# A change to a kernel

A Trainium2 kernel in Tile for eight cores. Each change is traced through the code before it is run; then its result is given, and at the end why.

## The inputs

From the reference program:

~~~python
D_MODEL = 1024
BATCH = 1
SEQ = 512
DEPTH = 2
N_META = 16
BLOCK_Q = 128
MIX_WIDTH = D_MODEL // 2
V_HEAD_DIM = 64
MLA_HEADS = MIX_WIDTH // V_HEAD_DIM
QK_NOPE_DIM = 64
QK_ROPE_DIM = 32
QK_HEAD_DIM = QK_NOPE_DIM + QK_ROPE_DIM
Q_LORA_RANK = 3 * D_MODEL // 8
KV_LORA_RANK = D_MODEL // 4
ROPE_BASE = 10000.0
CONV_WIDTH = MIX_WIDTH
CONV_K = 3
S5_WIDTH = MIX_WIDTH
S5_GROUP = 16
S5_GROUPS = S5_WIDTH // S5_GROUP
S5_STATE = 64
N_BRANCH = 3
D_FF = 128 * ((8 * D_MODEL // 3 + 127) // 128)
ALPHA = (2.0 * DEPTH) ** 0.25
BETA = (8.0 * DEPTH) ** -0.25
LN_EPS = 1e-5
RMS_EPS = 1e-6
IN_SPLITS = (Q_LORA_RANK, KV_LORA_RANK, QK_ROPE_DIM, CONV_WIDTH, CONV_WIDTH, CONV_WIDTH, S5_WIDTH, N_BRANCH * D_MODEL)
D_IN = sum(IN_SPLITS)
kernel_name = "hybrid_mla_shortconv_s5_deepnorm_macaron"
~~~

The reference program's inputs, by name, type and shape, before any split over the cores:

~~~text
x: bfloat16 [1, 512, 1024]
meta: bfloat16 [16, 1024]
ffn1_w_gate: bfloat16 [2, 1024, 2816]
ffn1_w_up: bfloat16 [2, 1024, 2816]
ffn1_w_down: bfloat16 [2, 2816, 1024]
ln1_g: bfloat16 [2, 1024]
ln1_b: bfloat16 [2, 1024]
w_in: bfloat16 [2, 1024, 5792]
mla_q_norm_g: bfloat16 [2, 384]
mla_w_uq: bfloat16 [2, 384, 768]
mla_kv_norm_g: bfloat16 [2, 256]
mla_w_ukv: bfloat16 [2, 256, 1024]
mla_w_o: bfloat16 [2, 512, 1024]
conv_w: bfloat16 [2, 3, 512]
conv_b: bfloat16 [2, 512]
conv_w_out: bfloat16 [2, 512, 1024]
s5_a_re: bfloat16 [2, 32, 64]
s5_a_im: bfloat16 [2, 32, 64]
s5_log_dt: bfloat16 [2, 32]
s5_b_re: bfloat16 [2, 32, 64, 16]
s5_b_im: bfloat16 [2, 32, 64, 16]
s5_c_re: bfloat16 [2, 32, 16, 64]
s5_c_im: bfloat16 [2, 32, 16, 64]
s5_d: bfloat16 [2, 32, 16]
s5_w_glu: bfloat16 [2, 512, 512]
s5_b_glu: bfloat16 [2, 512]
s5_w_out: bfloat16 [2, 512, 1024]
w_o: bfloat16 [2, 1024, 1024]
ln2_g: bfloat16 [2, 1024]
ln2_b: bfloat16 [2, 1024]
ffn2_w_gate: bfloat16 [2, 1024, 2816]
ffn2_w_up: bfloat16 [2, 1024, 2816]
ffn2_w_down: bfloat16 [2, 2816, 1024]
ln3_g: bfloat16 [2, 1024]
ln3_b: bfloat16 [2, 1024]
~~~

## The kernel

This version passes the check below. Parts that the changes do not touch are left out, as marked.

~~~python
import math
import numpy as np
import ml_dtypes
from concourse import mybir
import concourse.bass as bass
G = [list(range(8))]
ACT = mybir.ActivationFunctionType
OP = mybir.AluOpType
BF = mybir.dt.bfloat16
F32 = mybir.dt.float32
I32 = mybir.dt.int32
T, H, S, NT, F = 528, 264, 8, 33, 8
QB = 88
ALPHA = math.sqrt(2.0)
PI = math.pi
TURN = 6.283185
MAGIC = 1.5 * 2.0 ** 23
def input_shard_spec():
    a = ("core_a", "core_b", "hbm")
    col = (None, None, a)
    row = (None, a, None)
    return {
# ... lines 23 to 37 left out
    tq = np.ones((128, T), np.float32)
# ... lines 39 to 60 left out
def kernel(tc, ins, outs):
    nc = tc.nc
    V, A, P, PE, SP = nc.vector, nc.scalar, nc.gpsimd, nc.tensor, nc.sync
    from contextlib import ExitStack
    es = ExitStack()
    with es:
# ... lines 67 to 70 left out
        sp = es.enter_context(tc.sbuf_pool(name="sp", bufs=2))
        pp = es.enter_context(tc.psum_pool(name="pp", bufs=2))
        ps1 = es.enter_context(tc.psum_pool(name="ps1", bufs=4))
        def pair():
            return pp.tile([128, 2, 512], F32, name="pair", tag="pair")
        def single(shape=(128, 512), dt=F32):
            return ps1.tile(list(shape), dt, name="single", tag="single")
        k_id, k_cst, k_f32 = _consts()
        ident = cp.tile([128, 128], BF, name="ident")[:]
        SP.dma_start(out=ident, in_=nc.inline_tensor(k_id, name="kident")[:, :])
        cst = cp.tile([128, 128 + QB + 2], BF, name="cst")
        sel, mask, selr = cst[:, 0:128], cst[:, 128:128 + QB], cst[:, 128 + QB:130 + QB]
        tqd = cp.tile([128, T + 256], F32, name="tqd")
        tq, dup, identf = tqd[:, 0:T], tqd[:, T:T + 128], tqd[:, T + 128:T + 256]
        m8 = [cp.tile([128, 8, H], BF, name="m8%d" % h) for h in range(2)]
        xg = [[cp.tile([128, 8, H], BF, name="xg%d%d" % (h, i)) for i in range(2)] for h in range(2)]
        rv = [cp.tile([128, 8, H], BF, name="rv%d" % h) for h in range(2)]
        cg = [cp.tile([128, 6, H], BF, name="cg%d" % h) for h in range(2)]
        eb = [cp.tile([128, 16, H], BF, name="eb%d" % h) for h in range(2)]
# ... lines 90 to 99 left out
        def nxt():
            nsem[0] += 1
            return cc.sems[nsem[0] - 1]
        def reduce_scatter(h, i):
            s = nxt()
            inc = cc.remote_dma_broadcast_einops(rv[h][:], m8[h][:], remote_sem=s,
                                                 rearrange="R p S f -> S p R f")
            cc.wait_inc(s, inc, acquire=[rv[h][:]])
        def gather(dst, src, pat, **sizes):
            s = nxt()
            inc = cc.remote_dma_broadcast_einops(dst, src, remote_sem=s, repeat=pat, sizes=sizes or None)
            cc.wait_inc(s, inc, acquire=[dst])
        def tmp2(tag):
            t = sp.tile([128, 2, 2, H], BF, name="t" + tag, tag=tag, bufs=1)
            return t[:].rearrange("p a b t -> p (a b t)")
        def tmp3(tag):
            t = sp.tile([128, 3, H], F32, name="t" + tag, tag=tag, bufs=1)
            return t[:].rearrange("p a t -> p (a t)").bitcast(BF)[:, 0:1024]
# ... lines 118 to 123 left out
        def load_block(i):
            t0, n, r = blocks[i]
            src = ins["meta"][:, :] if r is None else ins["x"][0, r:r + n, :]
            SP.dma_start(out=xr[i][0:n, :], in_=src)
# ... lines 128 to 131 left out
        W = [dict(), dict()]
        gates = cp.tile([1, 64], BF, name="gates")
        hist = []
        def paced(out, in_):
            if len(hist) > 1:
                n = len(hist)
                SP.dma_start(out=gates[0:1, n % 64:n % 64 + 1], in_=hist[-2])
            SP.dma_start(out=out, in_=in_)
            v = out[0:1] if len(out.shape) == 2 else out[0:1, 0]
            hist.append(v[0:1, 0:1])
        def load_ffn_paced(l, nm):
            alloc_ffn(l, nm)
            wg, wu, wd = W[l][nm]
            for t, n in ((wg, "_w_gate"), (wu, "_w_up")):
                src = ins[nm + n][l].rearrange("(k p) c -> p k c", p=128)
                for k in range(0, 8, 4):
                    paced(t[:, k:k + 4], src[:, k:k + 4])
            d = ins[nm + "_w_down"][l]
            for k in range(2):
                paced(wd[:, k], d[128 * k:128 * k + 128])
            paced(wd[0:96, 2], d[256:352])
        def alloc_ffn(l, nm):
            wg = ffp.tile([128, 8, 352], BF, name="wg", tag="wg")
            wu = ffp.tile([128, 8, 352], BF, name="wu", tag="wu")
            wd = ffp.tile([128, 3, 1024], BF, name="wd", tag="wd")
            W[l][nm] = (wg, wu, wd)
        def load_gate(l, nm):
            alloc_ffn(l, nm)
            SP.dma_start(out=W[l][nm][0][:], in_=ins[nm + "_w_gate"][l].rearrange("(k p) c -> p k c", p=128))
        def load_up(l, nm):
            SP.dma_start(out=W[l][nm][1][:], in_=ins[nm + "_w_up"][l].rearrange("(k p) c -> p k c", p=128))
        def load_ffn(l, nm):
            load_gate(l, nm)
            load_up(l, nm)
        def load_down(l, nm):
            wd = W[l][nm][2]
            d = ins[nm + "_w_down"][l]
            SP.dma_start(out=wd[:, 0:2, :], in_=d[0:256].rearrange("(k p) c -> p k c", p=128))
            SP.dma_start(out=wd[0:96, 2, :], in_=d[256:352])
        def load_win(l):
            w = wp.tile([128, 8, 768], BF, name="win", tag="win")
            src = ins["w_in"][l].rearrange("(k p) c -> p k c", p=128)
            P.memset(w[:, :, 80:96], 0.0)
            paced(w[:, :, 0:48], src[:, :, bass.ds(pid * 48, 48)])
            paced(w[:, :, 48:80], src[:, :, bass.ds(pid * 32 + 384, 32)])
            paced(w[:, :, 96:128], src[:, :, 640:672])
            for j, off in enumerate((672 + 512, 672 + 1536, 672, 672 + 1024)):
                paced(w[:, :, 128 + 64 * j:192 + 64 * j],
                             src[:, :, bass.ds(pid * 64 + off, 64)])
            for i in range(3):
                paced(w[:, :, 384 + 128 * i:512 + 128 * i],
                             src[:, :, bass.ds(pid * 128 + 2720 + 1024 * i, 128)])
            W[l]["in"] = w
        def prep_mix(l):
            uq = W[l]["uq"]
            P.tensor_scalar(uq[:, :, 96:112], uq[:, :, 80:96], -1.0, 0.0, OP.mult, OP.add)
            P.tensor_copy(uq[:, :, 112:128], uq[:, :, 64:80])
        def load_mix(l):
            d = W[l]
            uq = wp.tile([128, 3, 128], BF, name="uq", tag="uq")
            wkv = wp.tile([128, 2, 128], BF, name="wkv", tag="wkv")
            wout = wp.tile([128, 3, 4, 128], BF, name="wout", tag="wout")
            glu = wp.tile([128, 4, 128], BF, name="glu", tag="glu")
            wo = wp.tile([128, 1024], BF, name="wo", tag="wo")
            def rows(dst, name, k):
                src = ins[name][l].rearrange("(r k j) c -> k r j c", r=8, k=k)
                for i in range(k):
                    SP.dma_start(out=dst[:, i], in_=src[i])
# ... lines 200 to 208 left out
        lnraw = cp.tile([96, 128], BF, name="lnraw")
        prm = cp.tile([128, 3, 4], BF, name="prm")
        braw = cp.tile([128, 2, 4, 16], BF, name="braw")
        craw = cp.tile([128, 2, 2, 64], BF, name="craw")
        sm = cp.tile([128, 2, 8], BF, name="sm")
# ... lines 214 to 230 left out
        cw = cp.tile([64, 6], BF, name="cw")
        SP.dma_start(out=cw[:], in_=ins["conv_w"].rearrange("l k c -> c (l k)"))
        SP.dma_start(out=sm[0:64, :, 3:4], in_=ins["conv_b"].rearrange("l c -> c l").unsqueeze(2))
        SP.dma_start(out=sm[64:128, :, 4:5], in_=ins["s5_b_glu"].rearrange("l c -> c l").unsqueeze(2))
        SP.dma_start(out=sm[64:128, :, 5:6], in_=ins["s5_d"].rearrange("l g h -> (g h) l").unsqueeze(2))
        SP.dma_start(out=sm[0:48, :, 6:7], in_=ins["mla_q_norm_g"].rearrange("l c -> c l").unsqueeze(2))
        SP.dma_start(out=sm[48:80, :, 6:7], in_=ins["mla_kv_norm_g"].rearrange("l c -> c l").unsqueeze(2))
        load_win(0)
        SP.dma_start(out=cst[:], in_=nc.inline_tensor(k_cst, name="kcst")[:, :])
# ... lines 240 to 243 left out
        def transpose_block(i):
            t0, n, r = blocks[i]
            h, t0 = divmod(t0, H)
            ps = single((128, 8, 128), BF)
            for f in range(8):
                PE.transpose(ps[:, f, 0:n], xr[i][0:n, f * 128:f * 128 + 128], idn[i])
            (V.tensor_copy if i % 2 else A.copy)(xg[h][1][:, :, t0:t0 + n], ps[:, :, 0:n])
        for i in (1, 0, 2):
            transpose_block(i)
        xown = [None, None]
        def own0(h):
            xo = xp.tile([128, 8, NT], F32, name="xr%d" % h, tag="xr%d" % h)
            V.tensor_copy(xo[:], xg[h][1][:, :, bass.ds(pidv * NT, NT)])
            xown[h] = xo
        ones = cp.tile([128, 128], BF, name="ones")
        P.memset(ones[:], 1.0 / 1024)
        lnp = cp.tile([128, 6, 2, 8], BF, name="lnp")
        lnE = cp.tile([128, 6, 2, 8, NT], BF, name="lnE")
        def prep_ln():
            ps = single((128, 1024), BF)
            PE.transpose(ps[:, 0:96], lnraw[:, :], ident[0:96, 0:96])
            V.tensor_copy(lnp[:].rearrange("p a l f -> p (a l f)"), ps[:, 0:96])
            for a in range(6):
                P.tensor_copy(lnE[:, a].rearrange("p l f t -> p (l f) t"),
                              lnp[:, a].rearrange("p l f -> p (l f)").unsqueeze(2).broadcast_to([128, 16, NT]))
        smf = cp.tile([128, 2, 8], F32, name="smf")
        tabC = cp.tile([128, 4, T], BF, name="tabC")
        tabS = cp.tile([128, 4, T], BF, name="tabS")
        mag = cp.tile([128, 4], F32, name="mag")
        BT = cp.tile([128, 8, 128], BF, name="BT")
        CT = cp.tile([128, 8, 128], BF, name="CT")
        CTn = cp.tile([128, 4, 128], BF, name="CTn")
        Dm = cp.tile([128, 2, 128], BF, name="Dm")
        bgl = cp.tile([128, 2], F32, name="bgl")
        th = cp.tile([128, 4], F32, name="th")
        posi, pos = tmp2("z1").bitcast(I32), tmp2("z0").bitcast(F32)
        def phases(l):
            if l == 0:
                P.iota(posi, pattern=[[1, T]], base=0, channel_multiplier=0)
                P.tensor_copy(pos, posi)
            E = P if l else V
            ars = []
            for j, tag in enumerate(("pr", "qr", "bs", "z1")):
                i, ph = 2 * l + j // 2, (0.25, 0.0)[j % 2]
                ar = tmp2(tag).bitcast(F32)
                if l:
                    an = tabS[:, 2:4].rearrange("p a t -> p (a t)").bitcast(F32)
                else:
                    an = sp.tile([128, 3, H], F32, name="an", tag="gt1", bufs=1)[:].rearrange("p a t -> p (a t)")[:, 0:T]
                E.tensor_scalar(ar, pos, th[:, i:i + 1], ph, OP.mult, OP.add)
                E.tensor_scalar(an, ar, MAGIC, -MAGIC, OP.add, OP.add)
                E.tensor_sub(ar, ar, an)
                ars.append(ar)
            return ars
        def tables(l, ars):
            for j, ar in enumerate(ars):
                A.activation((tabC, tabS)[j % 2][:, 2 * l + j // 2, :], ar, ACT.Sin, scale=TURN)
        def transpose8(src, dst):
            ps = single((128, 8, 128), BF)
            sv = src.rearrange("p l t c x -> p (l t c) x")
            for i in range(8):
                PE.transpose(ps[:, i, :], sv[:, i, :], ident)
            V.tensor_copy(dst[:], ps[:])
        def prep_small():
            P.tensor_copy(smf[:], sm[:])
            P.tensor_copy(smf[0:64, :, 0:3], cw[:].rearrange("p (l k) -> p l k", l=2))
            P.tensor_scalar(bgl[:], smf[:, :, 4], 0.5, 0.0, OP.mult, OP.add)
            for l in range(2):
                P.tensor_scalar(Dm[:, l], ident, smf[:, l, 5:6], 0.0, OP.mult, OP.add)
        def prep_s5():
            pf = cp.tile([128, 3, 4], F32, name="pf")
            V.tensor_copy(pf[:], prm[:])
            are, aim = pf[:, 0, :], pf[:, 1, :]
            def t4(nm):
                return cp.tile([128, 4], F32, name=nm)
# ... lines 319 to 324 left out
            nn = cp.tile([128, 2, 4], F32, name="nn")
            V.tensor_scalar(th[:], th[:], 1 / (2 * PI), None, OP.mult)
            V.tensor_scalar(nn[:, 0], th[:], MAGIC, -MAGIC, OP.add, OP.add)
            V.tensor_sub(th[:], th[:], nn[:, 0])
            sc = cp.tile([128, 2, 4], F32, name="sc")
            V.tensor_scalar(sc[:, 0], th[:], 0.25, None, OP.add)
            V.tensor_copy(sc[:, 1], th[:])
            V.tensor_scalar(nn[:], sc[:], MAGIC, -MAGIC, OP.add, OP.add)
            V.tensor_sub(sc[:], sc[:], nn[:])
            yield
            ars = phases(0)
            yield
            A.activation(sc[:], sc[:], ACT.Sin, scale=TURN)
            tables(0, ars)
            yield
            X = tmp3("gt0").rearrange("p (l t c x) -> p l t c x", l=2, t=2, c=2)
            Y = tmp3("gt1").rearrange("p (l t c x) -> p l t c x", l=2, t=2, c=2)
# ... lines 342 to 362 left out
            b1 = cp.tile([128, 4, 16], F32, name="b1")
            b2 = cp.tile([128, 4, 16], F32, name="b2")
            bb = cp.tile([128, 2, 2, 2, 16], F32, name="bb")
# ... lines 366 to 382 left out
            mk = cp.tile([128, 4], F32, name="mk")
# ... lines 384 to 394 left out
            def __init__(self, h):
                self.h = h
            def rhs(self, f):
                return xg[self.h][1][:, f]
            def out(self, ap):
                return ap
        class XG:
            def __init__(self, t):
                self.t = t
            def rhs(self, f):
                return self.t[:, :, f * NT:f * NT + NT]
            def out(self, ap):
                return ap.rearrange("p (s t) -> p s t", s=8)
        xcur = [X0(0), X0(1)]
        xlow = [None, None]
        def evac_rows(h, mm, scale, on_dve=False):
            for j in range(4):
                ps = pair()
                for i in range(2):
                    mm(2 * j + i, ps[:, i, 0:H])
                o = m8[h][:].rearrange("p s (f t) -> p f s t", f=8)[:, 2 * j:2 * j + 2]
                src = ps[:, :, 0:H].rearrange("p f (s t) -> p f s t", s=8)
                if on_dve:
                    for i in range(2):
                        V.tensor_scalar(o[:, i], src[:, i], scale, None, OP.mult)
                else:
                    A.activation(o, src, ACT.Copy, scale=scale)
                yield
        def ffn(l, nm, h, ri, on_dve=False):
            wg, wu, wd = W[l][nm]
            x = xcur[h]
            hs = sp.tile([128, 3, H], BF, name="hs", tag="hs")
            for m in range(3):
                n = 128 if m < 2 else 96
                pg, pu = single(), single()
                t = sp.tile([128, H], F32, name="ft", tag="ft")
                for ps, w in ((pg, wg), (pu, wu)):
                    for f in range(8):
                        PE.matmul(x.out(ps[0:n, 0:H]), w[:, f, m * 128:m * 128 + n], x.rhs(f),
                                  start=f == 0, stop=f == 7)
                    if ps is pg:
                        A.activation(t[0:n], ps[0:n, 0:H], ACT.Tanh, scale=0.5)
                        yield
                V.scalar_tensor_tensor(t[0:n], t[0:n], 1.0, pg[0:n, 0:H], OP.add, OP.mult)
                V.tensor_mul(hs[0:n, m], t[0:n], pu[0:n, 0:H])
                yield
            def mm(f, out):
                for k in range(3):
                    n = 128 if k < 2 else 96
                    PE.matmul(out, wd[0:n, k, f * 128:f * 128 + 128], hs[0:n, k],
                              start=k == 0, stop=k == 2)
            yield from evac_rows(h, mm, 0.25, on_dve)
            reduce_scatter(h, ri)
        def rsqrt(v, n, p, tag):
            yi = sp.tile([128, n], I32, name="rq" + tag, tag="rq" + tag)
            y = yi[0:p].bitcast(F32)
            V.tensor_scalar(yi[0:p], v.bitcast(I32), 1, None, OP.logical_shift_right)
            V.tensor_scalar(yi[0:p], yi[0:p], -1.0, 1597463007.0, OP.mult, OP.add)
            t = sp.tile([128, n], F32, name="rt" + tag, tag="rt" + tag)
            V.tensor_mul(t[0:p], y, v)
            V.tensor_mul(t[0:p], t[0:p], y)
            V.scalar_tensor_tensor(t[0:p], t[0:p], -10.0 / 3.0, t[0:p], OP.add, OP.mult)
            V.scalar_tensor_tensor(y, t[0:p], 5.0, y, OP.add, OP.mult)
            return y
        def layer_norm(l, i, h, last=False):
            pz = single()
            for r in range(8):
                PE.matmul(pz[:, 0:H], ident, rv[h][:, r], start=r == 0, stop=r == 7)
            z = sp.tile([128, 8, NT], F32, name="lnz", tag="lnz")
            V.scalar_tensor_tensor(z[:].rearrange("p f t -> p (f t)"), xown[h][:].rearrange("p f t -> p (f t)"),
                                   ALPHA, pz[:, 0:H], OP.mult, OP.add)
            zz = sp.tile([128, 8, 2, NT], BF, name="zz", tag="zz")
            A.activation(zz[:, :, 1], z[:], ACT.Square)
            V.tensor_copy(zz[:, :, 0], z[:])
            yield
            ps = single()
            for f in range(8):
                PE.matmul(ps[:, 0:2 * NT], ones[:], zz[:, f].rearrange("p a t -> p (a t)"), start=f == 0, stop=f == 7)
            ms = sp.tile([128, NT], F32, name="lnm", tag="lnm")
            A.activation(ms[:], ps[:, 0:NT], ACT.Square)
            mb = ps[:, 0:NT].unsqueeze(1).broadcast_to([128, 8, NT])
            V.tensor_sub(z[:], z[:], mb)
            vr = sp.tile([128, NT], F32, name="lnv", tag="lnv")
            V.scalar_tensor_tensor(vr[:], ps[:, NT:2 * NT], 1e-5, ms[:], OP.add, OP.subtract)
            vr = rsqrt(vr[:], NT, 128, "ln")
            V.scalar_tensor_tensor(z[:], z[:], 0.375, vr.unsqueeze(1).broadcast_to([128, 8, NT]), OP.mult, OP.mult)
            yield
            xo = sp.tile([128, 8, NT], BF, name="xo", tag="xo")
            xf = xp.tile([128, 8, NT], F32, name="xr%d" % h, tag="xr%d" % h)
            V.tensor_mul(z[:], z[:], lnE[:, 2 * i, l])
            bE = lnE[:, 2 * i + 1, l]
            if i == 0:
                V.tensor_add(xf[:], z[:], bE)
                V.tensor_copy(xo[:], xf[:])
            else:
                V.tensor_add(xo[:], z[:], bE)
            xown[h] = xf
            if last:
                ps = single((128, 8, 128), BF)
                for f in range(8):
                    PE.transpose(ps[0:NT, f, :], xo[:, f, :], ident)
                xt = m8[h][0:NT].rearrange("p s f -> p (s f)")[:, 0:1024]
                V.tensor_copy(xt, ps[0:NT].rearrange("p f c -> p (f c)"))
                store(h, xt)
                return
            dst = xg[h][(l * 3 + i) % 2]
            gather(dst[:], xo[:].rearrange("p f t -> p (f t)"), "R p f -> S p R f")
            xcur[h] = XG(dst)
            if i:
                P.tensor_add(xf[:], z[:], bE)
            if i == 0:
                xl = sp.tile([128, 8, NT], BF, name="xl", tag="xl", bufs=1)
                V.tensor_sub(xl[:], xf[:], xo[:])
                low = xg[h][(l * 3 + i + 1) % 2]
                gather(low[:], xl[:].rearrange("p f t -> p (f t)"), "R p f -> S p R f")
                xlow[h] = XG(low)
        L = [dict(), dict()]
        def proj_tile(l, h, c0, out, fine=False):
            xs = [xcur[h], xlow[h]] if fine else [xcur[h]]
            for i, x in enumerate(xs):
                for f in range(8):
                    PE.matmul(x.out(out), W[l]["in"][:, f, c0:c0 + 128], x.rhs(f),
                              start=i + f == 0, stop=i == len(xs) - 1 and f == 7)
        def proj_a(l, h):
            d = L[h]
            ps = single()
            proj_tile(l, h, 0, ps[:, 0:H], fine=True)
            kc = d["kc"] = kcs[h]
            hs = slice(H * h, H * h + H)
            V.tensor_mul(kc[0:32], ps[96:128, 0:H], tqd[64:96, hs])
            V.tensor_mul(kc[32:64], ps[96:128, 0:H], tqd[96:128, hs])
            sq = sp.tile([128, H], BF, name="csq", tag="csq")
            A.activation(sq[0:80], ps[0:80, 0:H], ACT.Square)
            yield
            PE.matmul(ps[:, 0:H], sel[0:80], sq[0:80], start=False, stop=True, skip_group_check=True)
            cs = sp.tile([128, H], BF, name="cs", tag="cs")
            A.activation(cs[0:96], ps[0:96, 0:H], ACT.Copy, scale=smf[0:96, l, 6:7])
            gather(cg[h][:], cs[0:96], "R (k j) t -> S (R j) k t", k=6, j=16)
        def proj_b(l, h):
            d = L[h]
            p1 = single()
            proj_tile(l, h, 128, p1[:, 0:H], fine=True)
            bu = sp.tile([128, H], BF, name="bu%d" % h, tag="bu%d" % h, bufs=1)
            A.copy(bu[64:128], p1[64:128, 0:H])
            b32 = sp.tile([64, H], F32, name="b32", tag="b32", bufs=1)
            A.copy(b32[:], p1[0:64, 0:H])
            d["bu"] = bu
            yield
            p2 = single()
            proj_tile(l, h, 256, p2[:, 0:H], fine=True)
            xb = sp.tile([128, H], F32, name="xb", tag="xb")
            A.copy(xb[64:128], p2[0:64, 0:H])
            V.tensor_mul(uc[:, 2 + H * h:2 + H * h + H], p2[64:128, 0:H], xb[64:128])
            yield
            e2 = sp.tile([128, H], BF, name="e2", tag="e2")
            d["e2"] = e2
            y = sp.tile([64, H], F32, name="cy", tag="cy", bufs=1)
            y2 = sp.tile([64, H], F32, name="cy2", tag="cy2", bufs=1)
# ... lines 553 to 557 left out
            P.tensor_add(y[:], y[:], y2[:])
            P.tensor_mul(e2[0:64], y[:], b32[:])
            yield
            bs = sp.tile([128, 2, 2, H], BF, name="bs", tag="bs", bufs=1)
            for t in range(2):
                ps = pair()
                for c in range(2):
                    PE.matmul(ps[:, c, 0:H], BT[64:128, (l * 2 + t) * 2 + c, :], bu[64:128], start=True, stop=True)
                A.copy(bs[:, t], ps[:, :, 0:H])
            hs = slice(H * h, H * h + H)
            cb = tabC[:, 2 * l:2 * l + 2, hs].unsqueeze(2).broadcast_to([128, 2, 2, H])
            sb_ = tabS[:, 2 * l:2 * l + 2, hs].unsqueeze(2).broadcast_to([128, 2, 2, H])
            d["cb"], d["sb"] = cb, sb_
            pr = sp.tile([128, 2, 2, H], BF, name="pr", tag="pr", bufs=1)
            qr = sp.tile([128, 2, 2, H], BF, name="qr", tag="qr", bufs=1)
            for t in range(2):
                V.tensor_mul(pr[:, t], bs[:, t], cb[:, t])
                V.tensor_mul(qr[:, t], bs[:, t], sb_[:, t])
            V.tensor_add(bs[:, :, 0], pr[:, :, 0], qr[:, :, 1])
            V.tensor_sub(bs[:, :, 1], pr[:, :, 1], qr[:, :, 0])
            z = sp.tile([128, 2, 2, H], BF, name="z%d" % h, tag="z%d" % h, bufs=1)
            zp = L[0].get("z") if h else None
            d["z"] = z
            yield
            for t in range(2):
                if t:
                    yield
                for c in range(2):
                    V.tensor_tensor_scan(z[:, t, c], mag[:, 2 * l + t:2 * l + t + 1].broadcast_to([128, H]),
                                         bs[:, t, c],
                                         zp[:, t, c, H - 1:H] if h else 0.0, OP.mult, OP.add)
        def proj_c(l, h):
            d = L[h]
            gt = sp.tile([128, 3, H], F32, name="gt%d" % h, tag="gt%d" % h, bufs=1)
            for i in range(3):
                ps = single()
                proj_tile(l, h, 384 + 128 * i, ps[:, 0:H])
                A.activation(gt[:, i], ps[:, 0:H], ACT.Tanh, scale=0.5)
                d["gt"] = gt
                yield
        def s5_y(l, h):
            d = L[h]
            z = d["z"]
            pr = sp.tile([128, 2, 2, H], BF, name="pr2", tag="pr", bufs=1)
            qr = sp.tile([128, 2, 2, H], BF, name="qr2", tag="qr", bufs=1)
            for t in range(2):
                V.tensor_mul(pr[:, t], z[:, t], d["cb"][:, t])
                V.tensor_mul(qr[:, t], z[:, t], d["sb"][:, t])
            ps = single()
            y = ps[:, 0:H]
            PE.matmul(y, Dm[64:128, l], d["bu"][64:128], start=True, stop=False)
            for t in range(2):
                i = (l * 2 + t) * 2
                PE.matmul(y, CT[:, i], pr[:, t, 0], start=False, stop=False)
                PE.matmul(y, CT[:, i + 1], pr[:, t, 1], start=False, stop=False)
                PE.matmul(y, CTn[:, i // 2], qr[:, t, 1], start=False, stop=False)
                PE.matmul(y, CT[:, i + 1], qr[:, t, 0], start=False, stop=t == 1)
            r = slice(64, 128)
            sq = sp.tile([128, H], F32, name="gsq", tag="gsq", bufs=1)
            A.activation(sq[r], ps[r, 0:H], ACT.Square)
# ... lines 618 to 620 left out
            th = sp.tile([128, H], BF, name="gth", tag="gth")
            A.activation(th[r], sq[r], ACT.Tanh, scale=math.sqrt(2 / PI))
            yield
            V.scalar_tensor_tensor(d["e2"][r], th[r], 1.0, ps[r, 0:H], OP.add, OP.mult)
            gather(e2g[h], d["e2"][:], "R (k j) t -> S (R j) k t", k=8, j=16)
        def glu(l, h):
            d = L[h]
            ps = single()
            for k in range(4):
                PE.matmul(ps[:, 0:H], W[l]["glu"][:, k], e2g[h][:, 4 + k], start=k == 0, stop=k == 3)
            r = slice(64, 128)
            th = sp.tile([128, H], BF, name="uth", tag="gth")
            A.activation(th[r], ps[r, 0:H], ACT.Tanh, scale=0.25, bias=bgl[r, l:l + 1])
            e3 = sp.tile([128, H], BF, name="e3", tag="e3")
            V.scalar_tensor_tensor(e3[r], th[r], 1.0, d["e2"][r], OP.add, OP.mult)
            gather(e3g[h], e3[r], "R (k j) t -> S (R j) k t", k=4, j=16)
        def attn(l, h):
            d = L[h]
            c = cg[h]
            hs = slice(H * h, H * h + H)
            st = single()
            for b in range(3):
                PE.matmul(st[0:QB, 2 * b:2 * b + 2], c[:, 5, b * QB:b * QB + QB], selr, start=True, stop=True)
            v6 = sp.tile([128, 6], F32, name="v6", tag="v6")
            sv = st[0:QB, 0:6].rearrange("p (b a) -> p a b", a=2)
            V.tensor_scalar(v6[0:QB, 0:3], sv[:, 1], 1.0 / 256, 1e-6, OP.mult, OP.add)
            V.tensor_scalar(v6[0:QB, 3:6], sv[:, 0], 1.0 / 384, 1e-6, OP.mult, OP.add)
            rs = rsqrt(v6[0:QB], 6, QB, "at")
            V.tensor_scalar(rs[:, 0:3], rs[:, 0:3], 0.375, None, OP.mult)
            V.tensor_scalar(rs[:, 3:6], rs[:, 3:6], 0.375 * 96 ** -0.5, None, OP.mult)
            ps = single()
            for b in range(3):
                for k in range(2):
                    PE.matmul(ps[0:QB, b * 128:b * 128 + 128], c[:, 3 + k, b * QB:b * QB + QB], W[l]["wkv"][:, k],
                              start=k == 0, stop=k == 1)
            kt = kts[h]
            for b in range(3):
                V.tensor_scalar(kt[0:QB, b, 0:64], ps[0:QB, b * 128:b * 128 + 64], rs[:, b:b + 1], None, OP.mult)
                A.activation(vh[0:QB, 3 * h + b, 0:64], ps[0:QB, b * 128 + 64:b * 128 + 128], ACT.Copy, scale=rs[:, b:b + 1])
            ps = single()
            for k in range(3):
                PE.matmul(ps[:, 0:H], W[l]["uq"][:, k], c[:, k], start=k == 0, stop=k == 2)
            qf = sp.tile([128, H], F32, name="qf", tag="qf", bufs=1)
            V.tensor_mul(qf[:], ps[:, 0:H], tq[:, hs])
            qh = sp.tile([128, H], BF, name="qh", tag="qh")
            A.copy(qh[:], qf[:])
            ql = sp.tile([128, H], BF, name="ql", tag="ql")
            V.tensor_sub(ql[:], qf[:], qh[:])
            yield
            ps = single()
            PE.matmul(ps[:, 0:H], dup, d["kc"][:], start=True, stop=False)
            for b in range(3):
                PE.matmul(ps[:, b * QB:b * QB + QB], kt[0:QB, b], identf[0:QB, 0:QB], start=False, stop=b == 2)
            A.copy(kh[:, hs], ps[:, 0:H])
            V.tensor_sub(kl[:, hs], ps[:, 0:H], kh[:, hs])
            ot = sp.tile([64, H], BF, name="ot", tag="ot")
            yield
            pts = []
            def norm(qb):
                mx, pt, nk = pts[qb]
                V.reciprocal(mx[0:QB, 3:4], mx[0:QB, 2:3])
                V.tensor_scalar(pt[0:QB, 0:nk], pt[0:QB, 0:nk], mx[0:QB, 3:4], None, OP.mult)
            for qb in range(3):
                gb = 3 * h + qb
                nk = (gb + 1) * QB
                sf = pair()[:].rearrange("p a b -> p (a b)") if nk > 512 else single()[:]
                qs = qh[:, qb * QB:qb * QB + QB]
                lo = min(nk - QB, 512)
                segs = [(0, nk - QB), (nk - QB, nk)]
                base = nk - QB
                doff = base if nk <= 512 else 512
                qsl = ql[:, qb * QB:qb * QB + QB]
                for a, b in ((qs, kh), (qs, kl), (qsl, kh)):
                    if base:
                        PE.matmul(sf[0:QB, 0:base], a, b[:, 0:base], start=a is qs and b is kh,
                                  stop=a is qsl, skip_group_check=True)
                    PE.matmul(sf[0:QB, doff:doff + QB], a, b[:, base:nk],
                              start=a is qs and b is kh and (base == 0 or doff == 512), stop=False, skip_group_check=True)
                PE.matmul(sf[0:QB, doff:doff + QB], ident[0:QB, 0:QB], mask[0:QB], start=False, stop=True, skip_group_check=True)
                mx = sp.tile([128, 4], F32, name="mx", tag="mx")
                pt = sp.tile([128, 6 * QB], BF, name="pt", tag="pt", bufs=3)
                rq = rs[:, 3 + qb:4 + qb]
                if nk <= 512:
                    V.reduce_max(mx[0:QB, 0:1], sf[0:QB, 0:nk], axis=mybir.AxisListType.X)
                    V.tensor_scalar(mx[0:QB, 1:2], mx[0:QB, 0:1], rq, -1.0, OP.mult, OP.mult)
                    A.activation(pt[0:QB, 0:nk], sf[0:QB, 0:nk], ACT.Exp, bias=mx[0:QB, 1:2], scale=rq,
                                 accum_out=mx[0:QB, 2:3])
                else:
                    V.reduce_max(mx[0:QB, 0:1], sf[0:QB, 0:base], axis=mybir.AxisListType.X)
                    V.reduce_max(mx[0:QB, 1:2], sf[0:QB, doff:doff + QB], axis=mybir.AxisListType.X)
# ... lines 711 to 722 left out
            def tr(qb):
                mx, pt, nk = pts[qb]
                tp = single((128, 6 * QB), BF)
                for b in range(3 * h + qb + 1):
                    PE.transpose(tp[0:QB, b * QB:b * QB + QB], pt[0:QB, b * QB:b * QB + QB], ident[0:QB, 0:QB])
                pT = sp.tile([128, 6 * QB], BF, name="pT", tag="pT")
                A.copy(pT[0:QB, 0:nk], tp[0:QB, 0:nk])
                tcs.append(pT)
            def pv(qb):
                op = single()
                gb = 3 * h + qb
                for b in range(gb + 1):
                    PE.matmul(op[:, 0:QB], vh[0:QB, b, :], tcs[qb][0:QB, b * QB:b * QB + QB], start=b == 0, stop=b == gb)
                A.copy(ot[:, qb * QB:qb * QB + QB], op[0:64, 0:QB])
# ... lines 737 to 747 left out
        def mix(l, h):
# ... lines 749 to 751 left out
            for i, src in ((1, e2g[h]), (0, e4g[h]), (2, e3g[h])):
# ... lines 753 to 755 left out
                m = sp.tile([128, H], F32, name="mm", tag="mm", bufs=3)
# ... lines 757 to 759 left out
            mx = sp.tile([128, H], BF, name="mx", tag="mixb")
            V.scalar_tensor_tensor(mx[:], acc[2][:], 0.25, acc[0][:], OP.mult, OP.add)
            yield
            def mm(f, out):
                PE.matmul(out, W[l]["wo"][:, f * 128:f * 128 + 128], mx[:], start=True, stop=True)
            yield from evac_rows(h, mm, 0.5)
            reduce_scatter(h, 1)
        uc = cp.tile([64, T + 2], F32, name="uc")
        kh = cp.tile([128, T], BF, name="kh")
        kl = cp.tile([128, T], BF, name="kl")
        vh = cp.tile([128, 6, 128], BF, name="vh")
# ... lines 771 to 773 left out
        for h in range(2):
            k = cp.tile([128, H], F32, name="kc%d" % h)
            P.memset(k[64:128], 0.0)
            kcs.append(k)
            k = cp.tile([128, 3, 128], F32, name="kt%d" % h)
            P.memset(k[:, :, 64:128], 0.0)
            kts.append(k)
        def store(h, xt):
            gather(fin[h], xt, "R t (a f) -> S (a t) R f", a=2)
            o = outs[0][0]
            for a in range(2):
                cs = slice(a * 512, a * 512 + 512)
                src = fin[h][a * NT:a * NT + NT]
                if h:
                    SP.dma_start(out=o[248:512, cs].rearrange("(r t) c -> t r c", r=8), in_=src)
                else:
                    SP.dma_start(out=o[0:17, cs], in_=src[16:NT, 0])
                    SP.dma_start(out=o[17:248, cs].rearrange("(r t) c -> t r c", r=7), in_=src[:, 1:8])
        def run(*gens):
            for g in gens:
                for _ in g or ():
                    pass
        def step(g, n=1):
            for _ in range(n):
                next(g, None)
        def weave(main, side, at):
            i = 0
            for _ in main:
                i += 1
                if i in at:
                    step(side)
            run(side)
        def once(f, *a):
            f(*a)
            return
            yield
        def _wr(n, f):
            def g(*a, **k):
                nm = '%s%s' % (n, str(a[:3]).replace(' ', ''))
                print('MARK B %s x %s' % (nm, nc.get_next_instruction_name()))
                r = f(*a, **k)
                print('MARK E %s x %s' % (nm, nc.get_next_instruction_name()))
                if hasattr(r, '__next__'):
                    def h():
                        i = 0
                        while True:
                            i += 1
                            print('MARK B %s.%d x %s' % (nm, i, nc.get_next_instruction_name()))
                            try:
                                next(r)
                            except StopIteration:
                                print('MARK E %s.%d x %s' % (nm, i, nc.get_next_instruction_name()))
                                return
                            print('MARK E %s.%d x %s' % (nm, i, nc.get_next_instruction_name()))
                            yield
                    return h()
                return r
            return g
# ... lines 832 to 838 left out
        glu = _wr('glu', glu)
        mix = _wr('mix', mix)
        es.enter_context(tc.manual_schedule())
        def ffn_ln(f, n):
            step(f, 2)
            step(n)
            step(f)
            step(n)
            step(f)
            step(n)
            run(n, f)
        es.enter_context(tc.manual_schedule())
        sp5 = prep_s5()
        a = ffn(0, "ffn1", 0, 0)
        step(a, 2)
        step(sp5)
        step(a, 2)
        step(sp5)
        step(a, 2)
        for i in range(3, 6):
            transpose_block(i)
        own0(1)
        step(sp5)
        run(a)
        prep_ln()
        step(sp5)
        step(sp5)
        ars = phases(1)
        step(sp5, 2)
        b = ffn(0, "ffn1", 1, 0)
        lnA = layer_norm(0, 0, 0)
        step(b, 4)
        step(lnA)
        step(b)
        step(lnA)
        step(b)
        run(lnA, b)
        tables(1, ars)
        run(sp5)
        prep_small()
        prep_mix(0)
        load_ffn_paced(1, "ffn1")
        for l in range(2):
            if l:
                ffn_ln(ffn(l, "ffn1", 0, 0), layer_norm(0, 2, 1))
                ffn_ln(ffn(l, "ffn1", 1, 0), layer_norm(l, 0, 0))
            cA, aA, bA, lnB = proj_c(l, 0), proj_a(l, 0), proj_b(l, 0), layer_norm(l, 0, 1)
            cB, aB, bB = proj_c(l, 1), proj_a(l, 1), proj_b(l, 1)
            atA, atB = attn(l, 0), attn(l, 1)
            sA, sB = s5_y(l, 0), s5_y(l, 1)
            mA, mB = mix(l, 0), mix(l, 1)
            step(cA, 2)
            step(lnB)
            step(aA)
            step(lnB)
            run(aA)
            step(bA)
            run(lnB)
            step(bA)
            step(cA)
            step(atA)
            step(bA, 2)
            step(cB)
            step(atA)
            step(cB)
            step(bA)
            step(atA)
            step(aB)
            step(atA)
            step(bA)
            step(atA)
            run(aB)
            step(bB)
            step(atA)
            step(sA)
            step(atA)
            step(bB)
            step(sA)
            step(atA)
            step(sA)
            step(cB)
            run(atA)
            if l == 0:
                load_win(1)
            step(atB)
            step(bB, 2)
            step(atB)
            glu(l, 0)
            step(bB)
            step(atB, 2)
            step(bB)
            step(atB)
            step(sB)
            step(mA)
            step(atB)
            run(mA)
            step(sB)
            step(atB)
            step(sB)
            step(atB)
            run(atB)
            lnA = layer_norm(l, 1, 0)
            step(lnA)
            glu(l, 1)
            run(lnA)
            run(mB)
            if l == 0:
                load_mix(1)
            ffn_ln(ffn(l, "ffn2", 0, 2), layer_norm(l, 1, 1))
            ffn_ln(ffn(l, "ffn2", 1, 2), layer_norm(l, 2, 0, last=l == 1))
            if l == 0:
                load_ffn_paced(1, "ffn2")
                prep_mix(1)
        run(layer_norm(1, 2, 1, last=True))
~~~

## The check

Each version is built for the chip and then run in the instruction-level simulator with its race detector on. The run must end, and the outputs must be finite and agree with the reference within bounds. A version can fail by a data race, a semaphore race, a deadlock, NaN or inf, wrong values, a read of memory that it has not written, or a refusal by the build. The simulator fills memory that was never written with NaN and refuses most reads of bytes that still belong to an earlier tile. Tile gives a tile its slot at its first write; tiles of one tag take their slots in the order in which the code first writes them, while other ready work may be reordered; a deadlock over slots is found when the kernel is built. The race detector takes semaphore waits and drains, with what follows from them, as order. Queue order serves between TensorE's matmuls and transposes, except in the row-tile case below; on another engine it does not order a compute instruction's write after an earlier compute instruction's read, whatever the distance. It also counts as data races, when nothing orders them, two engines on one PSUM bank and 32-partition quadrant, reads included; two matmuls from different row tiles of one tiling mode into one bank and quadrant; and two Pool instructions in which different Q7 cores both read or both write the same 16 partitions, the cores being counted from each operand's start partition. A wait on an engine's compute instruction covers its earlier compute instructions. Most reads of SBUF or PSUM bytes last written under another tensor's name are refused, padding included.

## Change 1, to the kernel above

~~~diff
--- before.py
+++ after.py
@@ -264,7 +264,7 @@
             PE.transpose(ps[:, 0:96], lnraw[:, :], ident[0:96, 0:96])
             V.tensor_copy(lnp[:].rearrange("p a l f -> p (a l f)"), ps[:, 0:96])
             for a in range(6):
-                P.tensor_copy(lnE[:, a].rearrange("p l f t -> p (l f) t"),
+                V.tensor_copy(lnE[:, a].rearrange("p l f t -> p (l f) t"),
                               lnp[:, a].rearrange("p l f -> p (l f)").unsqueeze(2).broadcast_to([128, 16, NT]))
         smf = cp.tile([128, 2, 8], F32, name="smf")
         tabC = cp.tile([128, 4, T], BF, name="tabC")
@@ -281,15 +281,14 @@
             if l == 0:
                 P.iota(posi, pattern=[[1, T]], base=0, channel_multiplier=0)
                 P.tensor_copy(pos, posi)
-            E = P if l else V
             ars = []
             for j, tag in enumerate(("pr", "qr", "bs", "z1")):
                 i, ph = 2 * l + j // 2, (0.25, 0.0)[j % 2]
                 ar = tmp2(tag).bitcast(F32)
-                if l:
-                    an = tabS[:, 2:4].rearrange("p a t -> p (a t)").bitcast(F32)
-                else:
-                    an = sp.tile([128, 3, H], F32, name="an", tag="gt1", bufs=1)[:].rearrange("p a t -> p (a t)")[:, 0:T]
+                an = tabS[:, 2:4].rearrange("p a t -> p (a t)").bitcast(F32)
+                if j > 1:
+                    an = tabC[:, 2:4].rearrange("p a t -> p (a t)").bitcast(F32)
+                E = P if j > 1 else V
                 E.tensor_scalar(ar, pos, th[:, i:i + 1], ph, OP.mult, OP.add)
                 E.tensor_scalar(an, ar, MAGIC, -MAGIC, OP.add, OP.add)
                 E.tensor_sub(ar, ar, an)
@@ -436,6 +435,7 @@
                         A.activation(t[0:n], ps[0:n, 0:H], ACT.Tanh, scale=0.5)
                         yield
                 V.scalar_tensor_tensor(t[0:n], t[0:n], 1.0, pg[0:n, 0:H], OP.add, OP.mult)
+                yield
                 V.tensor_mul(hs[0:n, m], t[0:n], pu[0:n, 0:H])
                 yield
             def mm(f, out):
@@ -448,12 +448,17 @@
         def rsqrt(v, n, p, tag):
             yi = sp.tile([128, n], I32, name="rq" + tag, tag="rq" + tag)
             y = yi[0:p].bitcast(F32)
+            t = sp.tile([128, n], F32, name="rt" + tag, tag="rt" + tag)
             V.tensor_scalar(yi[0:p], v.bitcast(I32), 1, None, OP.logical_shift_right)
+            yield
             V.tensor_scalar(yi[0:p], yi[0:p], -1.0, 1597463007.0, OP.mult, OP.add)
-            t = sp.tile([128, n], F32, name="rt" + tag, tag="rt" + tag)
+            yield
             V.tensor_mul(t[0:p], y, v)
+            yield
             V.tensor_mul(t[0:p], t[0:p], y)
+            yield
             V.scalar_tensor_tensor(t[0:p], t[0:p], -10.0 / 3.0, t[0:p], OP.add, OP.mult)
+            yield
             V.scalar_tensor_tensor(y, t[0:p], 5.0, y, OP.add, OP.mult)
             return y
         def layer_norm(l, i, h, last=False):
@@ -465,7 +470,7 @@
                                    ALPHA, pz[:, 0:H], OP.mult, OP.add)
             zz = sp.tile([128, 8, 2, NT], BF, name="zz", tag="zz")
             A.activation(zz[:, :, 1], z[:], ACT.Square)
-            V.tensor_copy(zz[:, :, 0], z[:])
+            P.tensor_copy(zz[:, :, 0], z[:])
             yield
             ps = single()
             for f in range(8):
@@ -476,18 +481,15 @@
             V.tensor_sub(z[:], z[:], mb)
             vr = sp.tile([128, NT], F32, name="lnv", tag="lnv")
             V.scalar_tensor_tensor(vr[:], ps[:, NT:2 * NT], 1e-5, ms[:], OP.add, OP.subtract)
-            vr = rsqrt(vr[:], NT, 128, "ln")
+            yield
+            vr = yield from rsqrt(vr[:], NT, 128, "ln")
             V.scalar_tensor_tensor(z[:], z[:], 0.375, vr.unsqueeze(1).broadcast_to([128, 8, NT]), OP.mult, OP.mult)
             yield
             xo = sp.tile([128, 8, NT], BF, name="xo", tag="xo")
             xf = xp.tile([128, 8, NT], F32, name="xr%d" % h, tag="xr%d" % h)
             V.tensor_mul(z[:], z[:], lnE[:, 2 * i, l])
             bE = lnE[:, 2 * i + 1, l]
-            if i == 0:
-                V.tensor_add(xf[:], z[:], bE)
-                V.tensor_copy(xo[:], xf[:])
-            else:
-                V.tensor_add(xo[:], z[:], bE)
+            V.tensor_add(xo[:], z[:], bE)
             xown[h] = xf
             if last:
                 ps = single((128, 8, 128), BF)
@@ -500,11 +502,10 @@
             dst = xg[h][(l * 3 + i) % 2]
             gather(dst[:], xo[:].rearrange("p f t -> p (f t)"), "R p f -> S p R f")
             xcur[h] = XG(dst)
-            if i:
-                P.tensor_add(xf[:], z[:], bE)
+            P.tensor_add(xf[:], z[:], bE)
             if i == 0:
                 xl = sp.tile([128, 8, NT], BF, name="xl", tag="xl", bufs=1)
-                V.tensor_sub(xl[:], xf[:], xo[:])
+                P.tensor_sub(xl[:], xf[:], xo[:])
                 low = xg[h][(l * 3 + i + 1) % 2]
                 gather(low[:], xl[:].rearrange("p f t -> p (f t)"), "R p f -> S p R f")
                 xlow[h] = XG(low)
@@ -540,6 +541,28 @@
             A.copy(b32[:], p1[0:64, 0:H])
             d["bu"] = bu
             yield
+            bs = sp.tile([128, 2, 2, H], BF, name="bs", tag="bs", bufs=1)
+            for t in range(2):
+                ps = pair()
+                for c in range(2):
+                    PE.matmul(ps[:, c, 0:H], BT[64:128, (l * 2 + t) * 2 + c, :], bu[64:128], start=True, stop=True)
+                A.copy(bs[:, t], ps[:, :, 0:H])
+            yield
+            hs = slice(H * h, H * h + H)
+            cb = tabC[:, 2 * l:2 * l + 2, hs].unsqueeze(2).broadcast_to([128, 2, 2, H])
+            sb_ = tabS[:, 2 * l:2 * l + 2, hs].unsqueeze(2).broadcast_to([128, 2, 2, H])
+            d["cb"], d["sb"] = cb, sb_
+            pr = sp.tile([128, 2, 2, H], BF, name="pr", tag="pr", bufs=1)
+            qr = sp.tile([128, 2, 2, H], BF, name="qr", tag="qr", bufs=1)
+            for t in range(2):
+                V.tensor_mul(pr[:, t], bs[:, t], cb[:, t])
+                yield
+                V.tensor_mul(qr[:, t], bs[:, t], sb_[:, t])
+                yield
+            V.tensor_add(bs[:, :, 0], pr[:, :, 0], qr[:, :, 1])
+            yield
+            V.tensor_sub(bs[:, :, 1], pr[:, :, 1], qr[:, :, 0])
+            yield
             p2 = single()
             proj_tile(l, h, 256, p2[:, 0:H], fine=True)
             xb = sp.tile([128, H], F32, name="xb", tag="xb")
@@ -558,23 +581,6 @@
             P.tensor_add(y[:], y[:], y2[:])
             P.tensor_mul(e2[0:64], y[:], b32[:])
             yield
-            bs = sp.tile([128, 2, 2, H], BF, name="bs", tag="bs", bufs=1)
-            for t in range(2):
-                ps = pair()
-                for c in range(2):
-                    PE.matmul(ps[:, c, 0:H], BT[64:128, (l * 2 + t) * 2 + c, :], bu[64:128], start=True, stop=True)
-                A.copy(bs[:, t], ps[:, :, 0:H])
-            hs = slice(H * h, H * h + H)
-            cb = tabC[:, 2 * l:2 * l + 2, hs].unsqueeze(2).broadcast_to([128, 2, 2, H])
-            sb_ = tabS[:, 2 * l:2 * l + 2, hs].unsqueeze(2).broadcast_to([128, 2, 2, H])
-            d["cb"], d["sb"] = cb, sb_
-            pr = sp.tile([128, 2, 2, H], BF, name="pr", tag="pr", bufs=1)
-            qr = sp.tile([128, 2, 2, H], BF, name="qr", tag="qr", bufs=1)
-            for t in range(2):
-                V.tensor_mul(pr[:, t], bs[:, t], cb[:, t])
-                V.tensor_mul(qr[:, t], bs[:, t], sb_[:, t])
-            V.tensor_add(bs[:, :, 0], pr[:, :, 0], qr[:, :, 1])
-            V.tensor_sub(bs[:, :, 1], pr[:, :, 1], qr[:, :, 0])
             z = sp.tile([128, 2, 2, H], BF, name="z%d" % h, tag="z%d" % h, bufs=1)
             zp = L[0].get("z") if h else None
             d["z"] = z
@@ -641,27 +647,28 @@
             st = single()
             for b in range(3):
                 PE.matmul(st[0:QB, 2 * b:2 * b + 2], c[:, 5, b * QB:b * QB + QB], selr, start=True, stop=True)
+            pk = single()
+            for b in range(3):
+                for k in range(2):
+                    PE.matmul(pk[0:QB, b * 128:b * 128 + 128], c[:, 3 + k, b * QB:b * QB + QB], W[l]["wkv"][:, k],
+                              start=k == 0, stop=k == 1)
+            pq = single()
+            for k in range(3):
+                PE.matmul(pq[:, 0:H], W[l]["uq"][:, k], c[:, k], start=k == 0, stop=k == 2)
             v6 = sp.tile([128, 6], F32, name="v6", tag="v6")
             sv = st[0:QB, 0:6].rearrange("p (b a) -> p a b", a=2)
             V.tensor_scalar(v6[0:QB, 0:3], sv[:, 1], 1.0 / 256, 1e-6, OP.mult, OP.add)
             V.tensor_scalar(v6[0:QB, 3:6], sv[:, 0], 1.0 / 384, 1e-6, OP.mult, OP.add)
-            rs = rsqrt(v6[0:QB], 6, QB, "at")
+            yield
+            rs = yield from rsqrt(v6[0:QB], 6, QB, "at")
             V.tensor_scalar(rs[:, 0:3], rs[:, 0:3], 0.375, None, OP.mult)
             V.tensor_scalar(rs[:, 3:6], rs[:, 3:6], 0.375 * 96 ** -0.5, None, OP.mult)
-            ps = single()
-            for b in range(3):
-                for k in range(2):
-                    PE.matmul(ps[0:QB, b * 128:b * 128 + 128], c[:, 3 + k, b * QB:b * QB + QB], W[l]["wkv"][:, k],
-                              start=k == 0, stop=k == 1)
             kt = kts[h]
             for b in range(3):
-                V.tensor_scalar(kt[0:QB, b, 0:64], ps[0:QB, b * 128:b * 128 + 64], rs[:, b:b + 1], None, OP.mult)
-                A.activation(vh[0:QB, 3 * h + b, 0:64], ps[0:QB, b * 128 + 64:b * 128 + 128], ACT.Copy, scale=rs[:, b:b + 1])
-            ps = single()
-            for k in range(3):
-                PE.matmul(ps[:, 0:H], W[l]["uq"][:, k], c[:, k], start=k == 0, stop=k == 2)
+                V.tensor_scalar(kt[0:QB, b, 0:64], pk[0:QB, b * 128:b * 128 + 64], rs[:, b:b + 1], None, OP.mult)
+                A.activation(vh[0:QB, 3 * h + b, 0:64], pk[0:QB, b * 128 + 64:b * 128 + 128], ACT.Copy, scale=rs[:, b:b + 1])
             qf = sp.tile([128, H], F32, name="qf", tag="qf", bufs=1)
-            V.tensor_mul(qf[:], ps[:, 0:H], tq[:, hs])
+            V.tensor_mul(qf[:], pq[:, 0:H], tq[:, hs])
             qh = sp.tile([128, H], BF, name="qh", tag="qh")
             A.copy(qh[:], qf[:])
             ql = sp.tile([128, H], BF, name="ql", tag="ql")
@@ -839,22 +846,29 @@
         glu = _wr('glu', glu)
         mix = _wr('mix', mix)
         es.enter_context(tc.manual_schedule())
+        def zipped(a, b, n):
+            for _ in range(n):
+                step(a)
+                step(b)
         def ffn_ln(f, n):
-            step(f, 2)
+            step(f, 3)
             step(n)
             step(f)
             step(n)
             step(f)
-            step(n)
+            step(n, 3)
+            step(f)
+            step(n, 4)
+            step(f, 3)
             run(n, f)
         es.enter_context(tc.manual_schedule())
         sp5 = prep_s5()
         a = ffn(0, "ffn1", 0, 0)
-        step(a, 2)
+        step(a, 3)
         step(sp5)
-        step(a, 2)
+        step(a, 3)
         step(sp5)
-        step(a, 2)
+        step(a, 3)
         for i in range(3, 6):
             transpose_block(i)
         own0(1)
@@ -863,16 +877,11 @@
         prep_ln()
         step(sp5)
         step(sp5)
-        ars = phases(1)
         step(sp5, 2)
         b = ffn(0, "ffn1", 1, 0)
         lnA = layer_norm(0, 0, 0)
-        step(b, 4)
-        step(lnA)
-        step(b)
-        step(lnA)
-        step(b)
-        run(lnA, b)
+        ffn_ln(b, lnA)
+        ars = phases(1)
         tables(1, ars)
         run(sp5)
         prep_small()
@@ -892,12 +901,16 @@
             step(aA)
             step(lnB)
             run(aA)
+            step(lnB, 7)
             step(bA)
             run(lnB)
             step(bA)
+            step(atA)
+            zipped(atA, bA, 6)
+            step(atA)
+            step(bA)
             step(cA)
-            step(atA)
-            step(bA, 2)
+            step(bA)
             step(cB)
             step(atA)
             step(cB)
@@ -916,20 +929,23 @@
             step(sA)
             step(atA)
             step(sA)
+            run(atA)
+            step(atB)
+            zipped(atB, bB, 6)
+            step(atB)
+            step(bB)
             step(cB)
-            run(atA)
             if l == 0:
                 load_win(1)
             step(atB)
-            step(bB, 2)
-            step(atB)
+            step(bB)
             glu(l, 0)
             step(bB)
             step(atB, 2)
             step(bB)
             step(atB)
+            step(mA)
             step(sB)
-            step(mA)
             step(atB)
             run(mA)
             step(sB)
~~~

### Trace

1. The diff in order.
 - `prep_ln`: the `lnE` copy moves from Pool to VectorE.
 - `phases`: the scratch `an` becomes `tabS[:, 2:4]` or `tabC[:, 2:4]`; j = 2, 3 run on Pool; the `gt1` scratch tile goes.
 - `ffn`: one more yield per m.
 - `rsqrt`: five yields, with tags `rq*` and `rt*`.
 - `layer_norm`: the `zz` copy, the `xf` add and the `xl` subtract go to Pool; there is one extra yield, and `rsqrt` is delegated.
 - `proj_b`: the `bs`/`pr`/`qr` block moves ahead of `p2`, with yields.
 - `attn`: three `single` tiles `st`, `pk`, `pq` at once, then the yields.
 - Driver: `zipped`, a new `ffn_ln`, new step counts, `phases(1)` later, `mA` before `sB`.

2. `lnE` copy. VectorE reads `lnp` and writes `lnE`, both BF in SBUF and whole tiles. The writer of `lnp` is the VectorE copy just above, and Tile generates that dependency. This closes.

3. `phases` scratch. Does `an` fit, and is anything live there? `tabS[:, 2:4]` is 2 × 528 BF, or 528 F32 after the bitcast, which equals T. `tables(0, ...)` writes indices 0 and 1 only. `tables(1, ...)` writes indices 2 and 3 after `phases(1)` has traced its last `E.tensor_sub(ar, ar, an)`. `an` is written before it is read on each trip, under the table's own name. Pool takes SBUF operands only here (`ar`, `pos`, `th`, `an`), so the rule that Pool cannot reach PSUM is not touched.

4. Tags `pr`, `qr`, `bs`, `z1` have one slot each. `phases(1)` now first writes them after `ffn_ln(b, lnA)`, long after `tables(0, ars)` read the former tiles. `tables(1, ars)` follows at once, and `proj_b` comes later. `pos` in `z0` is still the last printed tile of that tag. The prep_s5 lines left out cannot be judged.

5. `layer_norm` on Pool. `P.tensor_copy(zz[:, :, 0], z[:])` has SBUF on both sides, and ScalarE writes the other half. `P.tensor_add(xf[:], z[:], bE)` precedes `P.tensor_sub(xl[:], xf[:], xo[:])`, and Tile adds the wait between them; all operands start at partition 0, so each Q7 core reads what it wrote itself. `xo` comes from VectorE, with Tile's wait. Closed.

6. Sections of `layer_norm`: S1 `zz`; S2 up to `vr`; S3 to S7 the five `rsqrt` yields; S8 the last `rsqrt` operation and the scaling; S9 the rest. In the main loop `lnB` gets 1 + 1 + 7 = 9 steps and ends, so `run(lnB)` finds nothing left. In `ffn_ln`, n gets 1 + 1 + 3 + 4 = 9. f gets 3 + 1 + 1 + 1 + 3 = 9 (three per m), and `run(n, f)` evacuates. All complete.

7. `single` has four slots. In `ffn_ln` the order of first writes is pg0, pu0, pz, pg1, ps, pu1, pg2, pu2. pg2 takes pg0's slot, released by then; pu2 follows pu0 in the same way. When `atA` starts it holds st, pk and pq; the six zipped `bA` steps take no `single`. `ps` in the next attn section is the fourth tile, and `p2` follows after `st` has been read. No slot cycle is seen there.

8. `attn` sections: A1 the three matmul groups; A2 to A6 `rsqrt`; A7 through `ql`; A8 `kh`/`kl`. `step(atA)`, six zipped steps and `step(atA)` reach A8 exactly. What the later steps leave of the omitted tail, if anything, is drained by `run(atA)`, and for `atB` by `run(atB)`.

9. `proj_b` before the change has sections p1, p2, conv, bs to z, scan t=0, scan t=1: six. The old driver steps `bA` 1 + 1 + 2 + 1 + 1 = 6 times. This exact fit also shows that the left-out lines 553 to 557 hold no yield, or else the passing version would stop before scan t=1.

10. `proj_b` after the change:
 - 1: p1. 2: `bs` from the pairs.
 - 3 to 6: the four `tensor_mul` lines, each followed by a yield.
 - 7: `tensor_add`. 8: `tensor_sub`.
 - 9: p2. 10: conv.
 - 11: `z = sp.tile(...)`, `d["z"] = z`, yield, with no instruction.
 - 12: scan t=0, ended by `if t: yield`.
 - 13: scan t=1.

 Seven yields were added, so there are thirteen sections.

11. Does the driver give thirteen steps to `bA`? The calls are `step(bA)` (1), `step(bA)` (2), `zipped(atA, bA, 6)` (3 to 8), `step(bA)` after A8 (9), `step(bA)` after `step(cA)` (10), `step(bA)` after the second `step(cB)` (11), and `step(bA)` after `aB`'s step (12). No `run(bA)` exists. Section 13 is never entered.

12. The same for `bB`: `step(bB)` after `run(aB)` (1), the next one before the second `step(sA)` (2), `zipped(atB, bB, 6)` (3 to 8), `step(bB)` (9), the one before `glu(l, 0)` (10), then two more (11, 12). `bB` too stops before scan t=1.

13. Does a reader need what was skipped? `s5_y` runs `for t in range(2)` and reads `z[:, t]` in both `V.tensor_mul` lines. `sA` takes its first step shortly after `bA`'s twelfth. At t=0, `z[:, 0]` was written by section 12. At t=1, `z[:, 1]` (2 × 264 BF, bytes 1056 to 2111 of each partition) has no writer: the only writer of `z` is `V.tensor_tensor_scan(z[:, t, c], ...)`.

14. Could those bytes hold something acceptable? Tag `z0` has one slot of 2112 bytes, and `pos`, 528 F32, occupied all of it earlier. The new tile `z0` took the slot with scan t=0 and wrote only bytes 0 to 1055. The rest was last written under the earlier tile's name, and a read of that is refused. No schedule changes this, since the instruction is absent.

15. Remaining places, briefly. `bs` of `bB` is first written after section 12 of `bA`, its last reader, so slot `bs` stays free of a cycle. `pr` and `qr` of `sA` are read in its first section, before the zipped steps of `bB` write that tag. `step(mA)` before `step(sB)` only reorders independent tiles on the printed lines; the body of `mix` is partly left out.

16. Forecast: the build finds no slot cycle on the printed lines. The fault met first, certain on every schedule, is the t=1 read of `z` in `s5_y(0, 0)`, whose scan is never issued because `bA` has thirteen sections and twelve steps. A refused read of another tile's bytes is expected.

Verdict before the run: it reads memory that it has not written, or goes out of bounds (chance of passing: 4 in 100).

### Result

The version read memory that it had not written, or went out of bounds.

~~~text
concourse.bass_interp.WorkerFailure: Worker process crashed during simulation: 1 (exit code 1), 2 (exit code 1), 3 (exit code 1), 4 (exit code 1), 5 (exit code 1), 6 (exit code 1), 7 (exit code 1), 8 (exit code 1)
Worker 1 raised RuntimeError: Attempt to read data for sbuf tensor z0_1191 (id: 144) accessed memory that's potentially conflicting with
- tz0_293 (line 113, id: 56)
(The other workers' errors are in this exception's `raised`, and on stderr.)
~~~

## Trying a fix

Steps 10 to 14 found this. The message's `z0_1191` is layer 0's `z` from `proj_b`; `tz0_293` (line 113) is the `tmp2` tile holding `pos`, still named in the half whose scan was never issued. Merging the empty section with scan t=0 gives twelve sections, for `bA` and `bB` alike.

~~~diff
--- before.py
+++ after.py
@@ -585,5 +585,4 @@
             zp = L[0].get("z") if h else None
             d["z"] = z
-            yield
             for t in range(2):
                 if t:
~~~

Both generators now issue scan t=0 in step 11 and scan t=1 in step 12, before `sA` and `sB` start, in both layers. No tile is added; the last read of `bs` in `bA` still precedes the first write in `bB`. The remaining risk is a race or wrong value later in the kernel, where the crash stopped the first run, perhaps from the new Pool work beside left-out lines. Chance of passing: 80 in 100.

The patched version passed the check.

The run confirms that twelve sections meet the twelve steps of `bA` and `bB`, and that no further fault showed; the patched version was not run on a chip. It cures the fault: the t=1 scans are issued before `s5_y` reads them. It adds no wait and gives up only the separate empty section, so scan t=0 stands one driver step earlier. `proj_b` serves both generators, so no other place needs mending.

## Why change 1 failed

The deciding rule is the check's stated one: most reads of bytes last written under another tensor's name are refused, and this one was. Before the change, six sections of `proj_b` met six steps, so both scans were issued and wrote all of `z` ahead of `s5_y`. A chip would be harmed too, by the code: the scan is absent from the program, so stale bits would enter the S5 branch (not run).

The trace in hindsight. The forecast was right. Steps 10 to 13 decided it: thirteen sections against twelve steps, and no other writer of `z[:, 1]`; step 14's name rule matches the message. Step 7 is false where it says "pg2 takes pg0's slot". By its own order of first writes pg2 is seventh; with four slots the fifth, ps, would follow pg0, while pg2 would follow pz. "pu2 follows pu0 in the same way" fails likewise, since pu0's slot would go to pu1, the sixth. No fault came of it, since the run reached the simulator, which also settles step 16's doubt about a slot cycle at build. Step 9 inferred that the left-out lines 553 to 557 hold no yield; the patched version agrees, since one more yield there would have left its twelve steps short of the t=1 scan. Step 4 left the omitted `prep_s5` lines open, and the pass shows no fault from them.

To carry over. When yields are added to a generator that is driven by counted `step` calls, recount its sections against every call, unless a `run` drains it before its readers are issued: counted `next(g, None)` calls leave the sections that they do not reach unissued without an error, and a reader of what those sections would have written then finds stale bytes.
